# A change to a kernel

A Trainium2 kernel in Tile. Each change is traced through the code before it is run; then its result is given, and at the end why.

## The inputs

From the reference program:

~~~python
D_MODEL = 2048
BATCH = 1
SEQ = 256
DEPTH = 1
DEC_BATCH = 8
DEC_SEQ = 4
PAST_LEN = 2048
PAGE_SIZE = 128
LRU_WIDTH = D_MODEL // 2
LRU_BLOCKS = 8
LRU_BS = LRU_WIDTH // LRU_BLOCKS
LRU_C = 8.0
CONV_W = 4
GLA_HEADS = 4
GLA_DK = D_MODEL // 4 // GLA_HEADS
GLA_DV = D_MODEL // 2 // GLA_HEADS
GLA_RANK = 16
GLA_TAU = 16.0
GLA_CHUNK = 64
MLSTM_HEADS = 4
MLSTM_WIDTH = D_MODEL // 2
MLSTM_DH = MLSTM_WIDTH // MLSTM_HEADS
MLSTM_QKV_BS = 4
MLSTM_NB = MLSTM_WIDTH // MLSTM_QKV_BS
MLSTM_CHUNK = 64
D_FF = 4 * D_MODEL
N_BRANCH = 3
EPS = 1e-6
SPLIT_SIZES = (LRU_WIDTH, GLA_HEADS * GLA_DK, GLA_HEADS * GLA_DK, GLA_HEADS * GLA_DV, GLA_RANK,
               GLA_HEADS * GLA_DV, MLSTM_WIDTH, MLSTM_WIDTH, 2 * MLSTM_HEADS, N_BRANCH * D_MODEL)
D_IN = (LRU_WIDTH + 2 * GLA_HEADS * GLA_DK + 2 * GLA_HEADS * GLA_DV + GLA_RANK
        + 2 * MLSTM_WIDTH + 2 * MLSTM_HEADS + N_BRANCH * D_MODEL)
kernel_name = 'hybrid_rglru_gla_mlstm_decoder_step'
~~~

The reference program's inputs, by name, type and shape:

~~~text
x_prompt: float32 [1, 256, 2048]
x_sample: float32 [8, 4, 2048]
c_prompt: float32 [1, 2048]
c_sample: float32 [8, 2048]
state_lru_h: float32 [1, 8, 1024]
state_lru_conv: float32 [1, 8, 3, 1024]
state_gla: float32 [1, 8, 4, 128, 256]
state_mlstm_C: float32 [1, 8, 4, 256, 256]
state_mlstm_n: float32 [1, 8, 4, 256]
state_mlstm_m: float32 [1, 8, 4]
state_mlstm_conv: float32 [1, 8, 3, 1024]
w_ada: float32 [1, 2048, 12288]
b_ada: float32 [1, 12288]
g_norm1: float32 [1, 2048]
g_norm2: float32 [1, 2048]
w_in: float32 [1, 2048, 12312]
lru_conv_w: float32 [1, 4, 1024]
lru_conv_b: float32 [1, 1024]
lru_w_a: float32 [1, 8, 128, 128]
lru_b_a: float32 [1, 1024]
lru_w_x: float32 [1, 8, 128, 128]
lru_b_x: float32 [1, 1024]
lru_lam: float32 [1, 1024]
gla_w_g2: float32 [1, 16, 512]
gla_b_g: float32 [1, 512]
gla_g_norm: float32 [1, 256]
ml_conv_w: float32 [1, 4, 1024]
ml_conv_b: float32 [1, 1024]
ml_w_q: float32 [1, 256, 4, 4]
ml_w_k: float32 [1, 256, 4, 4]
ml_w_v: float32 [1, 256, 4, 4]
ml_b_if: float32 [1, 8]
ml_g_norm: float32 [1, 256]
w_br_lru: float32 [1, 1024, 2048]
w_br_gla: float32 [1, 1024, 2048]
w_br_ml: float32 [1, 1024, 2048]
w_out: float32 [1, 2048, 2048]
w_ff1: float32 [1, 2048, 8192]
w_ff2: float32 [1, 8192, 2048]
g_final: float32 [2048]
~~~

## The kernel

This version passes the check below. Parts that the changes do not touch are left out, as marked.

~~~python
import math
from contextlib import ExitStack, nullcontext
import concourse.bass as bass
import concourse.tile as tile
from concourse import mybir
from concourse._compat import with_exitstack
F32 = mybir.dt.float32
F32R = mybir.dt.float32r
AF = mybir.ActivationFunctionType
ALU = mybir.AluOpType
AX = mybir.AxisListType
P = 128
D = 2048
KT = D // P
NP = 256
NB = 8
TS = 4
NS = NB * TS
N = NP + NS
EPS = 1e-6
BIG = 3.4028235e38
SH1, SC1, GT1, SH2, SC2, GT2 = range(6)
# ... lines 23 to 37 left out
B_LRU, B_Q, B_GATE, B_MX, B_MO, B_MG = 0, 2, 6, 8, 10, 12
@with_exitstack
def trunk(ctx, tc, io):
    nc = tc.nc
    PSUM = bass.MemoryType.PSUM
    V, S, G, T, Q = nc.vector, nc.scalar, nc.gpsimd, nc.tensor, nc.sync
    cp = ctx.enter_context(tc.tile_pool(name="cp", bufs=1))
    big = ctx.enter_context(tc.tile_pool(name="big", bufs=1))
    wp = ctx.enter_context(tc.tile_pool(name="wp", bufs=3))
    sp = ctx.enter_context(tc.tile_pool(name="sp", bufs=2))
    pm = ctx.enter_context(tc.tile_pool(name="pm", bufs=4, space=PSUM))
# ... lines 49 to 54 left out
    def nm(s):
        uid[0] += 1
        return f"{s}_{uid[0]}"
# ... lines 58 to 65 left out
    def sc(shape, tag, bufs=2):
# ... lines 67 to 69 left out
    G.dma_start(par, io["par"])
# ... lines 71 to 77 left out
    ones = cp.tile([P, P], F32, tag="ones", name="ones")
    V.memset(ones, 1.0)
# ... lines 80 to 83 left out
    def t288(dt=F32):
        return sp.tile([P, N], dt, tag="t288", name=nm("t288"), bufs=5)
# ... lines 86 to 90 left out
    def head_bcast(p, r, w=N):
        def f(h):
            T.matmul(p[:, 0:w], ident[:, 32 * h:32 * h + 1].to_broadcast([P, P]), r[:, 0:w], start=True, stop=True)
        return f
    at = {"raw": (None,), "hi": (None,), "lo": (None,), "n": 0}
    bufs = {"raw": 3, "hi": 3, "lo": 3}
    def weight_tile(kind):
        i = at[kind][at["n"] % len(at[kind])]
        dt = F32 if kind == "raw" else F32R
        if i is None:
            return wp.tile([P, 1024], dt, tag=kind, name=nm(kind), bufs=bufs[kind])
        if i == "st":
            return sp.tile([P, 1028], dt, tag="st", name=nm("st"), bufs=2)[:, 0:1024]
        return flat(slot(i, dt))[:, 0:1024]
    def weight_tiles():
        at["n"] += 1
        return [weight_tile(n) for n in ("raw", "hi", "lo")]
    def stream(w, blk, act, kt, evac, g0=0, width=512, ahead=True, k0=0, kg=2, behind=None):
        nm_t = width // P
        pss = [pm.tile([P, 512], F32, tag="mm", name=nm("mm")) for _ in range(nm_t)]
        for g in range(k0 // kg, kt // kg):
            with tc.high_priority() if ahead else nullcontext():
                raw, hi, lo = (t.rearrange("p (k m) -> p k m", k=kg) for t in weight_tiles())
                Q.dma_start(raw, w[blk, g0 + g].rearrange("p (k m) -> p k m", k=kg))
                pace["hi"] = S.activation(hi, raw, AF.Copy)
                with tc.issue_after(behind.ins) if behind and g == 0 else nullcontext():
                    pace["lo"] = V.tensor_tensor(out=lo, in0=raw, in1=hi.bitcast(F32), op=ALU.subtract)
            def part(m, kk, i):
                k = kg * g + kk
                ps, ms = pss[m][:, :N], slice(m * P, (m + 1) * P)
                xh, xl = act(k)
                w, x = ((hi, xh), (hi, xl), (lo, xh))[i]
                pace["last"] = T.matmul(ps, w[:, kk, ms], x, start=k == k0 and i == 0, stop=k == kt - 1 and i == 2)
            if behind and g == 0:
                for i in range(3):
                    for kk in range(kg):
                        for m in range(nm_t):
                            with tc.issue_after(pace["last"].ins) if pace["last"] else nullcontext():
                                part(m, kk, i)
                yield
                continue
            for m in range(nm_t):
                for kk in range(kg):
                    for i in range(3):
                        part(m, kk, i)
                if g == kt // kg - 1:
                    with tc.high_priority():
                        evac(m, pss[m][:, :N])
            yield
    pace = {"every": (), "n": 0, "last": None}
    def every(p, skip=0):
        pace.update(every=p.split(), n=-skip)
    def run(gen):
        for _ in gen:
            if pace["every"]:
                if pace["n"] >= 0:
                    step(pace["every"][pace["n"] % len(pace["every"])])
                pace["n"] += 1
            for g in list(side):
                with tc.high_priority(), ExitStack() as behind:
                    for e in ("last", "lo", "hi", "prod"):
                        behind.enter_context(tc.issue_after(pace[e].ins))
                    if next(g, side) is side:
                        side.remove(g)
    side = []
    def beside(g):
        side.append(g)
        return g
    def finish(g):
        while g in side:
            if next(g, side) is side:
                side.remove(g)
    ct, th9 = (t288()[:, 0:KT * 9].rearrange("p (k c) -> p k c", k=KT) for _ in range(2))
    Q.dma_start(ct, io["ct"])
    S.activation(th9, ct, AF.Tanh, scale=0.5)
    V.scalar_tensor_tensor(th9, th9, 1.0, ct, ALU.add, ALU.mult)
    silc = cp.tile([P, KT * 9 + 23], F32, tag="silc", name="silc")
    V.memset(silc[:, KT * 9:], 0.0)
    V.tensor_scalar(silc[:, 0:KT * 9].rearrange("p (k c) -> p k c", k=KT), th9, 0.5, None, ALU.mult)
    mod = cp.tile([P, 6, KT, 9], F32, tag="mod", name="mod")
    modf = mod.rearrange("p j k c -> p (j k c)")
    bada = Pm("bada").rearrange("p (j k) -> p j k", j=6)
    def by_feature(ps, h, n):
        t = t288()[:, 0:n]
        V.transpose(t, ps[:, 256 * h:256 * h + n])
        return t.rearrange("p (m c) -> p m c", c=32)
    slots = {"ids": (None,), "n": 1, "queue": Q}
    halves_of = {}
    def raw_tile():
        i = slots["ids"][slots["n"] % len(slots["ids"])]
        slots["n"] += 1
        if i is None:
            return [ring.tile([P, 2048], F32, tag="ag", name=nm("ag"))]
        if i in ("xh", "xl"):
            if i not in halves_of:
                halves_of[i] = flat(big.tile([P, KT, N], F32, tag=i, name=nm(i)))[:, 0:4096].rearrange("p (i m) -> p i m", i=2), [0, 1]
            t, turn = halves_of[i]
            turn.reverse()
            return [t[:, turn[0]]]
        if i == "st":
            return [sp.tile([P, 1028], F32, tag="st", name=nm("st"), bufs=2)[:, 0:1024] for _ in range(2)]
        return [flat(slot(i))[:, 0:2048]]
    def cond_product(name, load, each, cols, stat, finish):
        acc_ = []
        def products(raw, q):
# ... lines 196 to 206 stand in the diff
        def end():
            hs = range(-(-cols // 1024))
            with tc.high_priority():
                pvs = [by_feature(acc_[0], h, min(256, cols // 4 - 256 * h)) for h in hs]
            for h in hs:
                with tc.high_priority():
                    finish(h, pvs[h])
        n = KT // each
        for q in range(n):
            def ld(q=q):
                raw = raw_tile()
# ... lines 218 to 246 stand in the diff
                        io["win"][B_Q:B_Q + nb, k // 2, :, 512 * (k % 2):512 * (k % 2) + 512].rearrange("b p m -> p b m"))
        def add(h, o):
            n = o.shape[1]
            while h and shifts[0] in side:
                yield
            for m in range(n):
                d = dst[h][:, m, 0:NP]
                V.tensor_scalar(d, d, o[:, m, 0:1], None, ALU.add)
                yield
            d = smp(dst[h])[:, 0:n]
            G.tensor_tensor(out=d, in0=d, in1=o[:, :, 1:9].unsqueeze(3).to_broadcast([P, n, NB, TS]), op=ALU.add)
        def end(h, pv):
            o = sc([P, 8, 9], "cor")[:, 0:pv.shape[1]]
            V.tensor_copy(o, pv[:, :, 0:9])
            shifts.append(beside(add(h, o)))
        return cond_product("cor", load, 1, 512 * nb, lambda k: modf[:, (SH1 * KT + k) * 9:(SH1 * KT + k) * 9 + 32], end)
    done = set()
# ... lines 264 to 271 stand in the diff
        for k in (GT1, SH2, SC2, GT2):
            yield from ada(k)
    left = units()
    also = {}
    def load_one():
        u = next(left, None)
        if u:
            held.append((u[0], u[1](), u[2], u[3]))
    def visit(n=99):
        for _ in range(min(n, len(held))):
            name, raw, products, end = held.pop(0)
            products(raw)
            if end:
                end()
                done.add(name)
    def step(cs):
# ... lines 288 to 296 stand in the diff
        while n not in done:
            if not held:
                load_one()
            visit()
    def sumsq(ps, x, k, s):
        if k == 0:
            S.activation(s, x, AF.Square)
            return
        sq = t288()
        pace["sq"] = S.activation(sq, x, AF.Square)
        if k < KT - 3:
            G.tensor_tensor(out=s, in0=s, in1=sq, op=ALU.add)
            sq = s
        elif k == KT - 3:
            pair.append(sq)
        elif k == KT - 2:
            V.tensor_tensor(out=sq, in0=sq, in1=pair.pop(), op=ALU.add)
# ... lines 314 to 319 stand in the diff
            V.transpose(t, src)
            c = sc([P, N // 32], "rsc", 1)
            S.activation(c, t[:, 0:N:32], AF.Sqrt, **ka)
            V.reciprocal(c, c)
            V.transpose(r.rearrange("p (a b) -> p a b", b=32), c.unsqueeze(2).to_broadcast([P, N // 32, 32]))
        return r
    def rstd_of(ps):
        return inv_sqrt(row("lf"), ps[:, :N], bias=eps, scale=1.0 / D)
    def smp(a):
        return a[..., NP:N].rearrange("p k (b t) -> p k b t", b=NB)
    def split(dst_h, dst_l, src):
        n = src.shape[1]
        step = 2 if len(src.shape) == 3 else n
        for a in range(0, n, step):
            r = slice(a, min(a + step, n))
            S.activation(dst_h[:, r], src[:, r], AF.Copy)
            V.tensor_tensor(out=dst_l[:, r], in0=src[:, r], in1=dst_h[:, r].bitcast(F32), op=ALU.subtract)
    def halves(a, b):
        return lambda k: a[:, k, :] if k < 8 else b[:, k - 8, :]
# ... lines 339 to 345 stand in the diff
    def act1(k):
        return xh[:, k, :], xl[:, k, :]
    win = io["win"]
    def to_slot(dst, base):
# ... lines 350 to 359 stand in the diff
            pace["sum"] = T.matmul(ps[:, :N], ones, sq, start=u == 0, stop=False)
        with tc.issue_after(pace["sum"].ins):
            visit(1)
    qk, vv = slot(8), slot(9)
    def pair_of(k):
        t = (xa, xb)[k // 8]
        return t[:, k % 8:k % 8 + 2, :], slice(k, k + 2)
    def samples(x, r, kind, op):
        xs, h = x[:, :, NP:N], xh[:, r, NP:N]
        V.tensor_tensor(out=smp(x), in0=smp(x), in1=mod[:, kind, r, 1:9].unsqueeze(3).to_broadcast([P, 2, NB, TS]), op=op)
        V.tensor_copy(h, xs)
        return V.tensor_tensor(out=xl[:, r, NP:N], in0=xs, in1=h.bitcast(F32), op=ALU.subtract)
    def scale(k, order=None):
        def then(i):
            if order is not None:
                order[i.ins.engine] = i
            return i
        def now(e):
            return tc.issue_after(order[e].ins) if order and e in order else nullcontext()
        x, r = pair_of(k)
        A, W = mybir.EngineType.Activation, mybir.EngineType.DVE
        with now(W):
            then(samples(x, r, SC1, ALU.mult))
        for i in range(2):
            f = mod[:, SC1, k + i, 0:1]
            with now(A):
                then(S.activation(xh[:, k + i, 0:NP], x[:, i, 0:NP], AF.Copy, scale=f))
            with now(W):
                l = then(V.scalar_tensor_tensor(xl[:, k + i, 0:NP], x[:, i, 0:NP], f, xh[:, k + i, 0:NP].bitcast(F32), ALU.mult, ALU.subtract))
        return l
    def normalise(k):
        x, r = pair_of(k)
        for i in range(2):
            V.scalar_tensor_tensor(x[:, i, 0:NP], x[:, i, 0:NP], mod[:, SC1, k + i, 0:1], rs[:, 0:NP], ALU.mult, ALU.mult)
        V.tensor_tensor(out=x[:, :, NP:N], in0=x[:, :, NP:N], in1=rs[:, NP:N].unsqueeze(1).to_broadcast([P, 2, NS]), op=ALU.mult)
    def shift(k):
        x, r = pair_of(k)
        samples(x, r, SH1, ALU.add)
        for i in range(2):
            f = mod[:, SH1, k + i, 0:1]
            S.activation(xh[:, k + i, 0:NP], x[:, i, 0:NP], AF.Identity, bias=f)
            V.scalar_tensor_tensor(xl[:, k + i, 0:NP], x[:, i, 0:NP], f, xh[:, k + i, 0:NP].bitcast(F32), ALU.add, ALU.subtract)
    def add_slot(dst, base):
        def f(m, p):
            d = dst[:, base + m, :]
            V.tensor_tensor(out=d, in0=d, in1=p, op=ALU.add)
        return f
    def by_rstd(dst, base):
        d = dst[:, base:base + 4, :]
# ... lines 409 to 446 stand in the diff
            if k != 8:
                yield
# ... lines 449 to 473 stand in the diff
    def conv_tile(x, y, w, b, m):
        S.activation(y[:, m, 0:NP], x[:, m, 0:NP], AF.Identity, bias=b[:, m:m + 1], scale=w[:, m, 3:4])
        for j in (2, 1, 0):
            s = 3 - j
            V.scalar_tensor_tensor(y[:, m, s:NP], x[:, m, 0:NP - s], w[:, m, j:j + 1], y[:, m, s:NP], ALU.mult, ALU.add)
    def conv(x, y, w, b, state, cout, scr, tiles=range(8)):
        w = w.rearrange("p (k j) -> p k j", k=8)
        f = flat(scr)
        xp = f[:, 0:448].rearrange("p (k b j) -> p k b j", k=8, b=NB)
        acc = f[:, 448:704].rearrange("p (k b t) -> p k b t", k=8, b=NB)
        tmp = f[:, 704:960].rearrange("p (k b t) -> p k b t", k=8, b=NB)
        co = f[:, 960:1176].rearrange("p (k j) -> p k j", k=8)
        G.dma_start(f[:, 1176:1368], io[state])
# ... lines 487 to 489 left out
        for j in range(4):
            wj = w[:, :, j:j + 1].unsqueeze(3).to_broadcast(bc)
            if j == 0:
                G.tensor_tensor(out=acc, in0=xp[:, :, :, 0:4], in1=wj, op=ALU.mult)
                G.tensor_tensor(out=acc, in0=acc, in1=b.unsqueeze(2).unsqueeze(3).to_broadcast(bc), op=ALU.add)
# ... lines 495 to 499 left out
        G.dma_start(io[cout], co)
# ... lines 501 to 503 left out
    def lru():
# ... lines 505 to 509 left out
        e, s, z, a_ = (sc([P, 8], f"lam{i}", 1) for i in range(4))
        S.activation(e, lam, AF.Abs)
        S.activation(e, e, AF.Exp, scale=-1.0)
        V.tensor_scalar(s, e, 2.0, None, ALU.add)
        V.reciprocal(s, s)
        V.tensor_tensor(out=s, in0=s, in1=e, op=ALU.mult)
        V.tensor_tensor(out=z, in0=s, in1=s, op=ALU.mult)
# ... lines 517 to 522 left out
        V.tensor_tensor(out=a_, in0=a_, in1=s, op=ALU.mult)
        ls = sc([P, 8], "lam4", 1)
        V.tensor_scalar(ls, lam, 0.0, None, ALU.min)
        V.scalar_tensor_tensor(ls, a_, -2.0, ls, ALU.mult, ALU.add)
        ls2, ls4 = sc([P, 8], "lam5", 1), sc([P, 8], "lam6", 1)
        V.tensor_scalar(ls2, ls, 2.0, None, ALU.mult)
        V.tensor_scalar(ls4, ls, 4.0, None, ALU.mult)
        hb = sc([P, 2, 8], "hb", 1)
        V.tensor_scalar(hb[:, 0, :], Pm("ba"), 0.5, None, ALU.mult)
        V.tensor_scalar(hb[:, 1, :], Pm("bx"), 0.5, None, ALU.mult)
        while not whole_x:
# ... lines 534 to 537 left out
        G.dma_start(flat(wax)[:, 0:2048], io["lruw"])
        yield from conv(lx, uc, Pm("lcw"), Pm("lcb"), "lst", "o_lconv", slot(1), range(4, 8))
        thr, thi, tt = slot(5), slot(0), slot(1)
        aa = thr
        ps = {}
        for n in range(8 + 2):
            if n >= 2:
                i = n - 2
                for j, t in ((0, thr), (1, thi)):
                    S.activation(t[:, i, :], ps.pop((i, j))[:, :N], AF.Tanh, bias=hb[:, j, i:i + 1], scale=0.5)
                S.activation(tt[:, i, :], thr[:, i, :], AF.Tanh, bias=ls2[:, i:i + 1], scale=ls2[:, i:i + 1])
                S.activation(aa[:, i, :], thr[:, i, :], AF.Exp, bias=ls4[:, i:i + 1], scale=ls4[:, i:i + 1])
            if n < 8:
                for j, w in ((0, wa), (1, wx)):
                    ps[n, j] = misc()
                    T.matmul(ps[n, j][:, :N], w[:, n, :], uc[:, n, :], start=True, stop=True)
            yield
        for h in range(4):
            S.activation(tt[:, 2 * h:2 * h + 2], tt[:, 2 * h:2 * h + 2], AF.Sqrt, scale=-0.25)
        yield
        for h in range(4):
            r = slice(2 * h, 2 * h + 2)
# ... lines 560 to 563 left out
        st = sc([P, 8, NB], "lh0", 1)
        V.tensor_tensor(out=st, in0=aa[:, :, NP:N:TS], in1=Pm("h0").rearrange("p (k b) -> p k b", k=8), op=ALU.mult)
        V.tensor_tensor(out=thi[:, :, NP:N:TS], in0=thi[:, :, NP:N:TS], in1=st, op=ALU.add)
# ... lines 567 to 569 left out
        for h in range(8):
            r = slice(h * N, (h + 1) * N)
# ... lines 572 to 574 left out
        ho = sc([P, 8, 9], "lho", 1)
        G.tensor_copy(ho[:, :, 0:1], hh[:, :, NP - 1:NP])
        G.tensor_copy(ho[:, :, 1:9], hh[:, :, NP + 3:N:TS])
        G.dma_start(io["o_lh"], ho)
        ylru.extend([slot(0, F32R), slot(1, F32R)])
        for h in range(4):
            r = slice(2 * h, 2 * h + 2)
# ... lines 582 to 585 left out
    with tc.issue_after(pace["hi"].ins):
# ... lines 587 to 589 left out
    for b in range(2):
        run(stream(win, B_LRU + b, act1, KT, to_slot(lx, 4 * b)))
        if b == 0:
            lru_ = beside(lru())
            wn = sp.tile([P, 1028], F32, tag="st", name=nm("st"), bufs=2)[:, 0:512].rearrange("p (k c) -> p k c", k=KT)
            Q.dma_start(wn, io["wsm"].rearrange("p (k c) -> p k c", k=KT))
    whole_x.append(lx)
    drain("cor")
    visit()
    every("")
    sm = cp.tile([P, N], F32, tag="sm", name="sm")
    with tc.high_priority(), tc.issue_after(pace["prod"].ins):
        p = misc()
        for i in range(4):
            for n, t in enumerate((xh, xl)):
# ... lines 605 to 616 left out
    slots.update(ids=(6, 7, "st", None), n=0)
# ... lines 618 to 620 left out
        S.activation(tmp, p, AF.Abs, bias=bias)
# ... lines 622 to 631 left out
        V.tensor_tensor(out=dst, in0=src.unsqueeze(1).to_broadcast([P, 4, NS]), in1=C("head").unsqueeze(2).to_broadcast([P, 4, NS]), op=ALU.mult)
# ... lines 633 to 644 left out
        V.tensor_tensor(out=dst[1], in0=src, in1=dst[0].bitcast(F32), op=ALU.subtract)
# ... lines 646 to 659 left out
        V.tensor_tensor(out=dst, in0=t[0], in1=t[1], op=ALU.add)
# ... lines 661 to 667 left out
        V.tensor_tensor(out=t[:, 1], in0=r, in1=t[:, 0].bitcast(F32), op=ALU.subtract)
# ... lines 669 to 674 left out
        V.tensor_tensor(out=z[:, a], in0=z[:, a], in1=p[:, :N].unsqueeze(1).to_broadcast([P, 2, N]), op=ALU.mult)
# ... lines 676 to 682 left out
    def gla():
# ... lines 684 to 699 left out
        V.tensor_tensor(out=g_cs[:, 0:4], in0=g_cs[:, 0:4], in1=ee[:, 0:4], op=ALU.subtract)
# ... lines 701 to 710 left out
        V.tensor_tensor(out=dp, in0=csp[:, :, :, 63:64].to_broadcast([P, 4, 4, 64]), in1=csp, op=ALU.subtract)
        css, ds_ = smp(cs), smp(d_)
        V.tensor_tensor(out=ds_, in0=css[:, :, :, 3:4].to_broadcast([P, 4, NB, TS]), in1=css, op=ALU.subtract)
# ... lines 714 to 721 left out
        S.activation(d_, d_, AF.Exp, scale=TAU)
        kd = kk_[:, 0:4, :]
        V.tensor_tensor(out=kd, in0=ke, in1=d_, op=ALU.mult)
        yield
        V.tensor_tensor(out=ke, in0=ke, in1=ee[:, 4:8], op=ALU.mult)
# ... lines 727 to 748 left out
        V.tensor_tensor(out=asb, in0=p[:, P:P + NS], in1=C("slo"), op=ALU.max)
# ... lines 750 to 779 left out
        for h in range(5):
            if h < 4:
                st = sp.tile([P, 1028], F32, tag="st", name=nm("st"), bufs=2)[:, 0:1024].rearrange("p (c e) -> p c e", c=4)
# ... lines 783 to 814 left out
        sq = [bb[:, h * N:h * N + N] for h in range(4)]
# ... lines 816 to 825 left out
        def load(n):
            tiles[n] = sp.tile([P, 1028], F32, tag="st", name=nm("st"), bufs=2)
            G.dma_start(tiles[n][:, 0:1024], io["gla"][n])
# ... lines 829 to 897 left out
    def merge(br, y, w):
        for b in range(4):
# ... lines 900 to 921 left out
            def ev(m, p):
# ... lines 923 to 935 left out
    slots.update(ids=(None, 7), n=0)
# ... lines 937 to 953 left out
        S.activation(rt, rt, AF.Exp, scale=-1.0)
        S.activation(rt, rt, AF.Ln, bias=1.0)
        yield
        V.tensor_tensor(out=lf, in0=lf, in1=rt, op=ALU.subtract)
        V.tensor_tensor_scan(gc, one, lf, 0.0, ALU.mult, ALU.add)
        yield
        V.tensor_tensor(out=ar, in0=ar, in1=gc, op=ALU.subtract)
# ... lines 961 to 964 left out
        V.tensor_tensor(out=rt[:, NP:N:TS], in0=ar[:, NP:N:TS], in1=m0, op=ALU.max)
# ... lines 966 to 968 left out
        V.tensor_tensor(out=gm, in0=gc, in1=mr, op=ALU.add)
# ... lines 970 to 975 left out
        S.activation(xr, gm, AF.Exp, scale=-1.0)
# ... lines 977 to 980 left out
        V.tensor_tensor(out=bt(rt[:, NP:N]), in0=bt(ar[:, NP:N]), in1=mrs[:, :, 3:4].to_broadcast([P, NB, TS]), op=ALU.subtract)
# ... lines 982 to 985 left out
        V.tensor_tensor(out=bt(srow[:, 2, :]), in0=m0.unsqueeze(2).to_broadcast([P, NB, TS]), in1=mrs, op=ALU.subtract)
# ... lines 987 to 991 left out
        V.tensor_tensor(out=srow, in0=srow, in1=eye.unsqueeze(1).to_broadcast([P, 3, NS]), op=ALU.mult)
        scol = sc([P, 3], "scol", 1)
        V.tensor_reduce(out=scol, in_=srow, axis=AX.X, op=ALU.add)
        csm = sc([P, 4, NB], "csm", 1)
        V.tensor_tensor(out=csm, in0=csr.unsqueeze(1).to_broadcast([P, 4, NB]), in1=C("hsel").unsqueeze(2).to_broadcast([P, 4, NB]), op=ALU.mult)
# ... lines 997 to 1007 left out
        gates_.update(mr=mr, xr=xr, scol=scol, csb=csb, col=col)
# ... lines 1009 to 1015 left out
    def mlstm():
# ... lines 1017 to 1030 left out
        V.tensor_tensor(out=w4, in0=Pm("wk4").rearrange("p (n c d) -> p n c d", n=8, c=4),
                        in1=Pm("wq").rearrange("p (n d) -> p n d", n=8).unsqueeze(2).to_broadcast([P, 8, 4, 4]), op=ALU.mult)
        V.tensor_reduce(out=wqk, in_=w4, axis=AX.X, op=ALU.add)
# ... lines 1034 to 1096 left out
        S.activation(psb, psb, AF.Exp, scale=-1.0)
        V.tensor_tensor(out=psb, in0=psb, in1=C("smask"), op=ALU.mult)
# ... lines 1099 to 1112 left out
        V.tensor_tensor(out=qt.rearrange("p (h i) -> p h i", h=4), in0=p[:, 0:256].rearrange("p (h i) -> p h i", h=4),
                        in1=cib.unsqueeze(2).to_broadcast([P, 4, 2 * NS]), op=ALU.mult)
        V.transpose(e0[:, 2048:2304], qt)
        V.tensor_tensor(out=psb, in0=psb, in1=pc[:, 0:NS], op=ALU.mult)
# ... lines 1117 to 1121 left out
        for h in range(4):
# ... lines 1123 to 1140 left out
                cst = sp.tile([P, 1028], F32, tag="st", name=nm("st"), bufs=2)
# ... lines 1142 to 1157 left out
            if h == 3:
                p = misc()
                for t, (a, b) in enumerate(((0, 256), (256, 384))):
                    for i in range(4):
                        T.matmul(p[32 * i:32 * i + 32, P * t:256], ones[:, 0:32], e0[:, 384 * i + a:384 * i + b],
# ... lines 1163 to 1170 left out
        vn = sc([P, 4, NB], "csm", 1)
        V.tensor_tensor(out=vn, in0=C("head").unsqueeze(2).to_broadcast([P, 4, NB]), in1=C("bcol").unsqueeze(1).to_broadcast([P, 4, NB]), op=ALU.mult)
# ... lines 1173 to 1175 left out
        pnb = sc([P, 4, 2, NB], "pnb", 1)
        s9 = flat(slot(9))
        mn = sc([P, 2], "gn5", 1)
        V.tensor_scalar(mn, Pm("mn"), 0.5, None, ALU.mult)
        sq = [row(n) for n in ("ar", "mr", "rt", "rr")]
# ... lines 1181 to 1190 left out
        def load(n):
            i = n % 4
            tiles[n] = sp.tile([P, 1028], F32, tag="st", name=nm("st"), bufs=2) if i < 2 else s9[:, 1028 * (i - 2):1028 * (i - 1)]
            G.dma_start(tiles[n], io["mC"][n])
# ... lines 1195 to 1198 left out
        def inter(n):
# ... lines 1200 to 1209 left out
            if q == 0:
                for j in range(4):
                    c = slice(64 * j, 64 * j + 64 + j // 3)
                    T.matmul(po[32 * j:32 * j + 32, c], psb[:, h], vs[:, c], start=False, stop=False, skip_group_check=True)
            if q == 3:
                pos[h] = sc([P, 257], "os", 1)
                S.copy(pos[h], po[:, 0:257])
        def update(n):
            h, q = n // 4, n % 4
            s4 = tiles[n].rearrange("p (b d e) -> p b d e", b=2, d=2)
            for i in range(2):
                b = 2 * q + i
                pu = misc().rearrange("p (d e) -> p d e", d=2)
                for d in range(2):
                    T.matmul(pu[:, d], kp[:, h, d * P:(d + 1) * P], vxs[h][:, b, :], start=True, stop=True)
                for d in range(2):
                    s = s4[:, i, d, 0:256]
                    V.scalar_tensor_tensor(s, s, csb[:, h, b:b + 1], pu[:, d], ALU.mult, ALU.add)
                s = s4[:, i, :, 256]
                V.scalar_tensor_tensor(s, s, csb[:, h, b:b + 1], pnb[:, h, :, b], ALU.mult, ALU.add)
        def store(n):
            S.dma_start(io["o_C_s"][n], tiles[n])
        def gather(h):
            gather_tokens(nT, h, pos[h])
            p = misc()
            r = slice(32 * h, 32 * h + 32)
            T.matmul(p[r, 0:NS], pos[h][:, 256:257].to_broadcast([P, NS]), eye, start=True, stop=True)
            V.tensor_copy(den[r, NP:N], p[r, 0:NS])
        def head(h):
            squares(sq[h], nT[:, 2 * h:2 * h + 2])
# ... lines 1240 to 1243 left out
        def do(s, f, *a):
            at.setdefault(s, []).append(lambda: f(*a))
        def pair(k):
# ... lines 1247 to 1254 left out
        for h in range(4):
            e = pair(2 * h + 1)
            do(e + (3 if h < 3 else 2), gather, h)
            do(e + (4 if h < 3 else 3), head, h)
        for k in range(8):
            s = pair(k)
            do(s, inter, 2 * k)
            do(s, inter, 2 * k + 1)
            for i in range(2):
                n = 2 * k + i
                do(s + i, update, n)
                do(s + i + 1, store, n)
                do(s + i - 3, load, n)
        for h in range(1, 4):
            do(pair(2 * h) - 3, values, h, 0)
            do(pair(2 * h) - 1, values, h, 1)
        def last():
# ... lines 1272 to 1274 left out
        def roots():
            r = row("gc")
            V.scalar_tensor_tensor(r, head_sums(sq), 1.0 / 256, den, ALU.mult, ALU.add)
            rs.extend(row_parts(slot(2, F32R), inv_sqrt(r, r)))
        do(e + 3, last)
        do(e + 4, roots)
        yield from steps(at)
        while not mos:
            yield
        mo = mos[0]
        y = slot(8, F32R), slot(9, F32R)
        for h in range(4):
            a = slice(2 * h, 2 * h + 2)
            V.scalar_tensor_tensor(nT[:, a], mo[:, a], 1.0, nT[:, a], ALU.add, ALU.mult)
            scaled_rows(y, nT, rs, h)
            yield
        yml.extend(y)
# ... lines 1292 to 1298 stand in the diff
        def ev_mo(m, p, b=b):
            S.activation(mo[:, 4 * b + m, :], p, AF.Tanh, scale=0.5)
        run(stream(win, B_MO + b, act1, KT, ev_mo))
    mos.append(mo)
    visit()
    slots.update(ids=(None, "st", 5), n=0)
    every("L L L V . . .", skip=6)
    merge(2, yml, io["wbm"])
    visit()
    slots.update(ids=(None, "st", 8, 9, "xh", "xh", "xl", "xl", "xh", "xh", None, "st", 8, 9), n=0)
    every("L L L L L L . V ." + " L L ." * 4 + 20 * " .", skip=6)
    x2 = (slot(4), slot(5))
    for i in range(4):
        S.dma_start(x2[i // 2][:, 4 * (i % 2):4 * (i % 2) + 4, :], io["x"][:, 4 * i:4 * i + 4, :])
    pss = longp()
    ssum = row("gc")
    def act_m(k):
        return mrg[k // 8][:, k % 8, :], mrg[2 + k // 8][:, k % 8, :]
    def resid(x, z, kind, k):
        V.scalar_tensor_tensor(x[:, 0:NP], z[:, 0:NP], mod[:, kind, k, 0:1], x[:, 0:NP], ALU.mult, ALU.add)
        t = sc([P, NS], "rs_t", 2)
        bc = [P, NB, TS]
        V.tensor_tensor(out=t.rearrange("p (b t) -> p b t", b=NB), in0=z[:, NP:N].rearrange("p (b t) -> p b t", b=NB),
                        in1=mod[:, kind, k, 1:9].unsqueeze(2).to_broadcast(bc), op=ALU.mult)
        V.tensor_tensor(out=x[:, NP:N], in0=x[:, NP:N], in1=t, op=ALU.add)
    xf = (slot(6), slot(7))
    def scaled(b):
        x, f = (t[b // 2][:, 4 * (b % 2):4 * (b % 2) + 4, :] for t in (x2, xf))
        for i in range(4):
            G.tensor_scalar(f[:, i, 0:NP], x[:, i, 0:NP], mod[:, SC2, 4 * b + i, 0:1], None, ALU.mult)
        G.tensor_tensor(out=smp(f), in0=smp(x), in1=mod[:, SC2, 4 * b:4 * b + 4, 1:9].unsqueeze(3).to_broadcast([P, 4, NB, TS]), op=ALU.mult)
    for b in range(4):
        def ev_o(m, p, b=b):
            k = 4 * b + m
            x = x2[k // 8][:, k % 8, :]
            resid(x, p, GT1, k)
            if k == KT - 1:
                with tc.high_priority(), tc.issue_after(pace["last"].ins):
                    visit(4)
                with tc.issue_after(pace["prod"].ins):
                    sumsq(pss, x, k, ssum)
                with tc.high_priority(), tc.issue_after(pace["sum"].ins):
                    visit()
            else:
                sumsq(pss, x, k, ssum)
            if k == KT - 4:
                S.activation(sc([P, 1], "warm", 1), ssum[:, 0:1], AF.Sqrt)
        if b == 3:
            drain(SC2)
            for i in range(3):
                scaled(i)
        run(stream(io["wout"], b, act_m, KT, ev_o))
    every("")
    scaled(3)
    rs = rstd_of(pss)
    xh2 = big.tile([P, KT, N], F32R, tag="xh", name="xh2")
    xl2 = big.tile([P, KT, N], F32R, tag="xl", name="xl2")
    with tc.high_priority():
        for k in range(KT):
            f = row(("ar", "mr")[k % 2])
            E = V if k < 2 else G
            h, l, sh = xh2[:, k, :], xl2[:, k, :], mod[:, SH2, k, 0:1]
# ... lines 1361 to 1363 left out
            E.tensor_tensor(out=fs, in0=fs, in1=mod[:, SH2, k, 1:9].unsqueeze(2).to_broadcast([P, NB, TS]), op=ALU.add)
# ... lines 1365 to 1368 left out
    pss = None
    def ff1(hb):
        hh, hl = slot(hb % 2, F32R), slot(2 + hb % 2, F32R)
        for b in range(2):
            def ev(m, p, b=b):
                r = t288()
# ... lines 1375 to 1378 left out
            run(stream(io["wf1"], 2 * hb + b, ahead=hb + b > 0, act=lambda k: (xh2[:, k, :], xl2[:, k, :]), kt=KT, evac=ev))
        return hh, hl
    def ff2(hb, h):
        for b in range(4):
            def ev(m, p, b=b):
                k = 4 * b + m
                a = facc[k // 8][:, k % 8, :]
                if hb == 0:
                    S.copy(a, p)
                    return
                x = x2[k // 8][:, k % 8, :]
                if hb < 7:
                    V.tensor_tensor(out=a, in0=a, in1=p, op=ALU.add)
                    if hb == 6:
# ... lines 1393 to 1399 stand in the diff
    h = ff1(0)
    at.update(raw=(None, None, 8))
    slots.update(ids=(9, None, "st"), n=0)
    every("L . . L . . L . . . . . V" + 7 * " .")
    for hb in range(8):
        hn = ff1(hb + 1) if hb < 7 else None
        if hb == 6:
            drain(GT2)
        if hb == 7:
            pss = longp()
            ssum = row("gc")
        ff2(hb, h)
        h = hn
    with tc.issue_after(pace["sq"].ins):
        for k in range(12, 14):
            x = x2[1][:, k - 8, :]
            S.activation(x, x, AF.Copy, scale=Pm("gf")[:, k:k + 1])
    rs = rstd_of(pss)
    for i, (a, b) in enumerate(((0, 1), (1, 3), (3, 6), (6, 8), (8, 11), (11, 14), (14, 16))):
        t = x2[a // 8][:, a % 8:(b - 1) % 8 + 1, :]
        with tc.high_priority():
            if b <= 14:
                V.tensor_tensor(out=t, in0=t, in1=rs.unsqueeze(1).to_broadcast([P, b - a, N]), op=ALU.mult)
# ... lines 1423 to 1426 left out
            (Q, S)[i % 2].dma_start(io["o_y"][:, a:b, :], t)
OUTS = {"o_y": (P, KT, N), "o_lh": (P, 8, 9), "o_lconv": (P, 8, 27), "o_mconv": (P, 8, 27), "o_gla_p": (P, 4, 256),
        "o_gla_s": (8, P, 1024), "o_C_p": (2, P, 1028), "o_C_s": (16, P, 1028), "o_m": (P, 9)}
def _consts():
    import numpy as np
    p = np.arange(P)
    f = np.float32
    c = {}
    i = np.arange(NS)
    c["bcol"] = (p[:, None] % 32) // TS == np.arange(NB)[None]
# ... lines 1437 to 1440 left out
    c["slo"] = np.where(sm, -BIG, 0.0)
    gm = (p[:, None] // 64 == p[None] // 64) & (p[:, None] <= p[None])
    c["glo"] = np.where(gm, -BIG, 0.0)
    c["causal"] = p[:, None] <= p[None]
    c["bdm"] = np.repeat((p[:, None] // 4 == np.arange(32)[None])[:, :, None], 4, 2).reshape(P, 128)
    c["hsel"] = p[:, None] == 32 * np.arange(4)[None]
    c["head"] = p[:, None] // 32 == np.arange(4)[None]
    c["half"] = p[:, None] // 64 == np.arange(2)[None]
    return np.concatenate([np.asarray(c[n], dtype=f) for n, _ in CONSTS], 1)
def kernel(**inputs):
    import numpy as np
    import concourse.bacc as _bacc
    from concourse.bass_utils import run_bass_kernel_spmd as _run
    I = {k: np.asarray(v) for k, v in inputs.items()}
    def pack(w, width=512):
        k, m = w.shape
        n = 1024 // width
        return np.ascontiguousarray(w.reshape(k // (n * P), n, P, m // width, width).transpose(3, 0, 2, 1, 4)).reshape(
            m // width, k // (n * P), P, 1024)
    def fm(v):
        v = v.reshape(v.shape[:-1] + (-1, P))
        return np.moveaxis(np.moveaxis(v, -1, 0), -1, 1)
    def flat(v):
        return v.reshape(v.shape[0], -1)
    wi = I["w_in"][0]
    win = np.concatenate([wi[:, 0:3072], wi[:, 3088:6160], wi[:, 6168:]], 1)
    wsm = np.concatenate([wi[:, 6160:6168].reshape(D, 2, 4).transpose(0, 2, 1).reshape(D, 8), wi[:, 3072:3088], np.zeros((D, 8), np.float32)], 1)
    c = np.concatenate([I["c_prompt"], I["c_sample"]], 0)
    def rows(v):
        return np.repeat(np.moveaxis(v, -1, 0), 32, 0).reshape(P, -1)
    bif = I["ml_b_if"][0]
    p = {
        "lcw": fm(I["lru_conv_w"][0]), "lcb": fm(I["lru_conv_b"][0]), "mcw": fm(I["ml_conv_w"][0]), "mcb": fm(I["ml_conv_b"][0]),
        "ba": fm(I["lru_b_a"][0]), "bx": fm(I["lru_b_x"][0]), "lam": fm(I["lru_lam"][0]),
        "g1": fm(I["g_norm1"][0]), "g2": fm(I["g_norm2"][0]), "gf": fm(I["g_final"]), "bg": fm(I["gla_b_g"][0]),
        "gn": fm(I["gla_g_norm"][0]), "mn": fm(I["ml_g_norm"][0]), "bada": fm(I["b_ada"][0]),
        "h0": fm(I["state_lru_h"][0]),
        "bi": rows(bif[0:4]), "bf": rows(bif[4:8]), "m0": rows(I["state_mlstm_m"][0]),
    }
    for n in "qkv":
        p["w" + n] = I["ml_w_" + n][0].reshape(8, P, 4).transpose(1, 0, 2)
    p["wk4"] = np.repeat(I["ml_w_k"][0].reshape(-1, 16), 4, 0).reshape(8, P, 16).transpose(1, 0, 2)
    par = np.concatenate([flat(p[n]) for n, _ in PARAMS], 1)
    x = np.concatenate([I["x_prompt"].reshape(NP, D), I["x_sample"].reshape(NS, D)], 0)
    mC = np.concatenate([I["state_mlstm_C"][0], I["state_mlstm_n"][0][..., None]], -1)
    arrays = {
# ... lines 1487 to 1493 stand in the diff
        "gla": np.ascontiguousarray(I["state_gla"][0].reshape(2, 4, 4, P, 256).transpose(2, 0, 3, 1, 4)).reshape(8, P, 1024),
        "mC": np.ascontiguousarray(mC.reshape(4, 2, 4, 2, P, 257).transpose(2, 0, 4, 1, 3, 5)).reshape(16, P, 1028),
    }
    nc = _bacc.Bacc("TRN2", target_bir_lowering=False, num_devices=1)
    io = {}
    for n, a in arrays.items():
        io[n] = nc.dram_tensor(n, a.shape, F32, kind="ExternalInput").ap()
    for n, s in OUTS.items():
        io[n] = nc.dram_tensor(n, s, F32, kind="ExternalOutput").ap()
    with tile.TileContext(nc, schedule_with_timeline_sim=True) as tc:
        trunk(tc, io)
    r = _run(nc, [arrays], core_ids=[0]).results[0]
    y = r["o_y"].transpose(2, 1, 0).reshape(N, D)
    lh = r["o_lh"].transpose(2, 1, 0).reshape(9, 1024)
    def convs(o):
        o = o.transpose(2, 1, 0).reshape(27, 1024)
        return o[0:3].reshape(1, 1, 3, 1024), o[3:].reshape(1, NB, 3, 1024)
    plc, slc = convs(r["o_lconv"])
    pmc, smc = convs(r["o_mconv"])
    gp = r["o_gla_p"].transpose(1, 0, 2).reshape(1, 1, 4, P, 256)
    gs = r["o_gla_s"].reshape(4, 2, P, 4, 256).transpose(1, 3, 0, 2, 4).reshape(1, NB, 4, P, 256)
    cp = r["o_C_p"].reshape(2, P, 2, 2, 257).transpose(0, 2, 3, 1, 4).reshape(1, 1, 4, 256, 257)
    cs = r["o_C_s"].reshape(4, 4, P, 2, 2, 257).transpose(1, 3, 0, 4, 2, 5).reshape(1, NB, 4, 256, 257)
    m = r["o_m"][::32].transpose(1, 0)
    c_ = np.ascontiguousarray
    return (c_(y[:NP].reshape(1, NP, D)), c_(y[NP:].reshape(NB, TS, D)),
            c_(lh[0:1].reshape(1, 1, 1024)), c_(plc), c_(gp), c_(cp[..., :256]), c_(cp[..., 256]), c_(m[0:1].reshape(1, 1, 4)), c_(pmc),
            c_(lh[1:].reshape(1, NB, 1024)), c_(slc), c_(gs), c_(cs[..., :256]), c_(cs[..., 256]), c_(m[1:].reshape(1, NB, 4)), c_(smc))
~~~

## The check

Each version is built for the chip and then run in the instruction-level simulator with its race detector on. The run must end, and the outputs must be finite and agree with the reference within bounds. A version can fail by a data race, a semaphore race, a deadlock, NaN or inf, wrong values, a read of memory that it has not written, or a refusal by the build. The simulator fills memory that was never written with NaN and refuses most reads of bytes that still belong to an earlier tile. Tile gives a tile its slot at its first write; tiles of one tag take their slots in the order in which the code first writes them, while other ready work may be reordered; a deadlock over slots is found when the kernel is built.

## Change 1, to the kernel above

~~~diff
--- before.py
+++ after.py
@@ -196,11 +196,13 @@
             if not acc_:
                 acc_.append(pa.tile([P, 512], F32, tag="pa", name=nm("pa")))
             ps = acc_[0]
-            w = cols // len(raw)
             for i in range(each):
                 k = each * q + i
-                for h, r in enumerate(raw):
-                    v = r[:, w * i:w * i + w].rearrange("p (m j f) -> p j m f", j=4, f=32)
+                n = each // len(raw)
+                views = [raw[i // n][:, cols * (i % n):cols * (i % n) + cols]] if n else raw
+                w = cols // len(views)
+                for h, v in enumerate(views):
+                    v = v.rearrange("p (m j f) -> p j m f", j=4, f=32)
                     for j in range(4):
                         pace["prod"] = T.matmul(ps[32 * j:32 * j + 32, h * w // 4:(h + 1) * w // 4], stat(k), v[:, j],
                                                 start=k == 0 and h == 0, stop=k == KT - 1, skip_group_check=True)
@@ -218,29 +220,39 @@
                 load(raw, q)
                 return raw
             yield name, ld, lambda raw, q=q: products(raw, q), end if q == n - 1 else None
-    def ada_finish(kind):
+    def ada_finish(kind, n=8):
         def finish(h, pv):
-            o = mod[:, kind, 8 * h:8 * h + 8, :]
-            V.tensor_tensor(out=o, in0=pv[:, :, 0:9], in1=bada[:, kind, 8 * h:8 * h + 8].unsqueeze(2).to_broadcast([P, 8, 9]), op=ALU.add)
+            r = slice(n * h, n * h + n)
+            o = mod[:, kind, r, :]
+            V.tensor_tensor(out=o, in0=pv[:, :, 0:9], in1=bada[:, kind, r].unsqueeze(2).to_broadcast([P, n, 9]), op=ALU.add)
             if kind in (SC1, SC2):
                 gg = Pm("g1" if kind == SC1 else "g2")
-                V.scalar_tensor_tensor(o, o, 1.0, gg[:, 8 * h:8 * h + 8].unsqueeze(2).to_broadcast([P, 8, 9]), ALU.add, ALU.mult)
+                V.scalar_tensor_tensor(o, o, 1.0, gg[:, r].unsqueeze(2).to_broadcast([P, n, 9]), ALU.add, ALU.mult)
         return finish
-    wada = io["wada"]
+    wada = {k: io["wada"][i] for i, k in enumerate((SH1, GT1, SH2, SC2, GT2))}
     def silu_c(k):
         return silc[:, 9 * k:9 * k + 32]
     def ada(kind):
         def load(raw, k):
             if len(raw) == 2:
                 for h in range(2):
-                    slots["queue"].dma_start(raw[h], wada[kind, h, k])
+                    slots["queue"].dma_start(raw[h], wada[kind][h, k])
             else:
-                slots["queue"].dma_start(raw[0].rearrange("p (h m) -> p h m", h=2), wada[kind, :, k].rearrange("h p m -> p h m"))
+                slots["queue"].dma_start(raw[0].rearrange("p (h m) -> p h m", h=2), wada[kind][:, k].rearrange("h p m -> p h m"))
         return cond_product(kind, load, 1, 2048, silu_c, ada_finish(kind))
     def ada_half(name, kind, h):
         def load(raw, q):
-            slots["queue"].dma_start(raw[0].rearrange("p (k m) -> p k m", k=2), wada[kind, h, 2 * q:2 * q + 2].rearrange("k p m -> p k m"))
+            for i, r in enumerate(raw):
+                n = 2 // len(raw)
+                a = 2 * q + n * i
+                slots["queue"].dma_start(r.rearrange("p (k m) -> p k m", k=n), wada[kind][h, a:a + n].rearrange("k p m -> p k m"))
         return cond_product(name, load, 2, 1024, silu_c, lambda _, pv: ada_finish(kind)(h, pv))
+    def ada_quarter(name, h):
+        def load(raw, q):
+            n = 2048 // len(raw)
+            for i, r in enumerate(raw):
+                Q.dma_start(r, io["wsc"][h, q, :, n * i:n * i + n])
+        return cond_product(name, load, 4, 512, silu_c, lambda _, pv: ada_finish(SC1, 4)(h, pv))
     def shift_product(dst, nb):
         def load(raw, k):
             slots["queue"].dma_start(raw[0][:, 0:512 * nb].rearrange("p (b m) -> p b m", b=nb),
@@ -264,8 +276,8 @@
     held = []
     shifts = []
     def units():
-        yield from ada_half("sc0", SC1, 0)
-        yield from ada_half("sc", SC1, 1)
+        for h in range(4):
+            yield from ada_quarter(f"sc{h}", h)
         yield from ada_half("sh0", SH1, 0)
         yield from ada_half("sh1", SH1, 1)
         yield from shift_product((qk, vv), NPRE)
@@ -288,9 +300,9 @@
         for c in cs:
             if c == "L":
                 load_one()
-            elif c == "V":
+            elif c in "VF":
                 with tc.high_priority(), tc.issue_after(pace["last"].ins):
-                    visit()
+                    visit(4 if c == "F" else 99)
             elif c in also:
                 also[c]()
     def drain(n):
@@ -314,6 +326,17 @@
         if k in (KT - 4, KT - 2, KT - 1):
             pace["sum"] = T.matmul(ps[:, :N], ones, sq, start=k == KT - 4, stop=k == KT - 1)
     pair = []
+    def sumsq_last(ps, x, k, s):
+        sq = s if k == 0 else t288()
+        pace["sq"] = S.activation(sq, x, AF.Square)
+        if 0 < k < KT - 4:
+            G.tensor_tensor(out=s, in0=s, in1=sq, op=ALU.add)
+        else:
+            pair.append(sq)
+        if k == KT - 1:
+            with tc.issue_after(pace["last"].ins):
+                for i, q in enumerate(pair):
+                    T.matmul(ps[:, :N], ones, q, start=i == 0, stop=i == 4)
     def inv_sqrt(r, src, **ka):
         with tc.high_priority():
             t = t288()
@@ -339,7 +362,7 @@
     xa, xb = slot(0), slot(1)
     xin = halves(xa, xb)
     for i in range(2):
-        S.dma_start(xa[:, 4 * i:4 * i + 4, :], io["x"][:, 4 * i:4 * i + 4, :])
+        S.dma_start(xa[:, 2 * i:2 * i + 2, :], io["x"][:, 2 * i:2 * i + 2, :])
     xh = big.tile([P, KT, N], F32R, tag="xh", name="xh1")
     xl = big.tile([P, KT, N], F32R, tag="xl", name="xl1")
     ps = longp()
@@ -350,10 +373,10 @@
         def f(m, p):
             S.copy(dst[:, base + m, :], p)
         return f
-    slots.update(ids=(2, 3, 4, 5, 6, 7, None, 9), n=0)
-    for u in range(8):
+    slots.update(ids=(2, 3, 4, 5, 6, 7, None, "st"), n=0)
+    for u in range(4):
         load_one()
-    for u in range(8):
+    for u in range(4):
         sq = t288()
         S.activation(sq, xin(u), AF.Square)
         with tc.issue_after(pace["prod"].ins) if u else nullcontext():
@@ -409,38 +432,39 @@
         V.tensor_tensor(out=d, in0=d, in1=rs.unsqueeze(1).to_broadcast([P, 4, N]), op=ALU.mult)
         yield
     def more_x():
-        i = len(xs_)
-        xs_.append(Q.dma_start(xb[:, 4 * i:4 * i + 4, :], io["x"][:, 8 + 4 * i:12 + 4 * i, :]))
+        k = 4 * len(xs_) + 4
+        xs_.append(Q.dma_start((xa, xb)[k // 8][:, k % 8:k % 8 + 4, :], io["x"][:, k:k + 4, :]))
     def norm_part():
-        for k in range(4 * len(sums), 4 * len(sums) + 4):
-            if k == 0:
-                with tc.issue_after(pace["hi"].ins):
-                    S.activation(ssq, xb[:, k, :], AF.Square)
-                continue
-            sq = t288()
+        for k in range(2 * len(sums) + 4, 2 * len(sums) + 6):
+            sq = ssq if k == 4 else t288()
             with tc.issue_after(pace["hi"].ins):
-                S.activation(sq, xb[:, k, :], AF.Square)
-            V.tensor_tensor(out=ssq, in0=ssq, in1=sq, op=ALU.add)
+                S.activation(sq, xin(k), AF.Square)
+            if k > 4:
+                V.tensor_tensor(out=ssq, in0=ssq, in1=sq, op=ALU.add)
         sums.append(0)
-    def second_half():
-        while len(sums) < 2:
+    def next_scales():
+        for h in range(1, 4):
+            while f"sc{h}" not in done:
+                yield
+            for k in (4 * h, 4 * h + 2):
+                scale(k)
+                yield
+    def first_shifts():
+        while len(sums) < 6:
             yield
         with tc.issue_after(pace["last"].ins):
             T.matmul(ps[:, :N], ones, ssq, start=False, stop=True)
         inv_sqrt(rs, ps[:, :N], bias=eps, scale=1.0 / D)
-        while "sc" not in done:
-            yield
-        for k in range(8, KT, 2):
-            scale(k)
-            yield
+        finish(scales)
         for k in range(0, KT, 2):
             normalise(k)
             yield
-        while "sh0" not in done:
-            yield
-        for k in range(0, 8, 2):
-            shift(k)
-            yield
+            if k == 6:
+                while "sh0" not in done:
+                    yield
+                for j in range(0, 8, 2):
+                    shift(j)
+                    yield
     def last_shifts():
         for k in range(8, KT, 2):
             shift(k)
@@ -449,25 +473,24 @@
     xs_, sums = [], []
     ssq, rs = row("rr"), row("lf")
     also.update(X=more_x, N=norm_part)
-    slots.update(ids=(2, 3, 4, 5, 6, 7, None), n=0)
     chain = {}
     with tc.high_priority():
         ready = scale(0, chain)
-        for k in range(2, 8, 2):
-            scale(k, chain)
+        scale(2, chain)
     G.tensor_copy(con[:, 0:1], mod[:, SC1, 0, 0:1])
     G.dma_start(con, io["con"])
-    every(". L X L LV LN XL LV LN LV L L L LV L L LLV L L L LV L L LLV")
-    pre = beside(second_half())
-    for h in range(2):
+    every("L L L LX V L LN LXN L FL LXN LLN FNL LN LL L FL L L FLL LL L FL LL")
+    scales = beside(next_scales())
+    pre = beside(first_shifts())
+    for k0, k1 in ((0, 4), (4, 8), (8, KT)):
         for b in range(NPRE):
-            ev = (add_slot if h else to_slot)((qk, vv)[b // 2], 4 * (b % 2))
-            run(stream(win, B_Q + b, act1, 8 + 8 * h, ev, k0=8 * h, behind=None if h or b else ready))
-            if h:
+            ev = (add_slot if k0 else to_slot)((qk, vv)[b // 2], 4 * (b % 2))
+            run(stream(win, B_Q + b, act1, k1, ev, k0=k0, behind=None if k0 or b else ready))
+            if k1 == KT:
                 beside(by_rstd((qk, vv)[b // 2], 4 * (b % 2)))
     finish(pre)
-    every("L L L L . V")
-    slots.update(ids=(5, 6, 7, None, 0, 3), n=0, queue=G)
+    every("L FL L L . V" + " L L L L . V" * 3)
+    slots.update(ids=(5, 3, 6, 7, None, 0), n=0, queue=G)
     rest = beside(last_shifts())
     for b in range(NPRE, 4):
         run(stream(win, B_Q + b, act1, KT, to_slot((qk, vv)[b // 2], 4 * (b % 2))))
@@ -1292,7 +1315,7 @@
     mos = []
     ml_ = beside(mlstm())
     merge(1, ygla, io["wbg"])
-    slots.update(ids=(None, 8), n=0)
+    slots.update(ids=(None, 8), n=0, queue=Q)
     every("L L . V" + 12 * " .", skip=11)
     mo = slot(3)
     for b in range(2):
@@ -1393,7 +1416,7 @@
                         resid(x, a, GT2, k)
                     return
                 resid(x, p, GT2, k)
-                sumsq(pss, x, k, ssum)
+                sumsq_last(pss, x, k, ssum)
                 if k < KT - 4:
                     S.activation(x, x, AF.Copy, scale=Pm("gf")[:, k:k + 1])
             run(stream(io["wf2"], b, lambda k: (h[0][:, k, :], h[1][:, k, :]), 8, ev, g0=4 * hb))
@@ -1487,7 +1510,8 @@
         "lst": np.ascontiguousarray(flat(fm(I["state_lru_conv"][0]))), "mst": np.ascontiguousarray(flat(fm(I["state_mlstm_conv"][0]))),
         "wg2": np.tile(np.pad(I["gla_w_g2"][0], ((8, 8), (0, 0))), (4, 1)),
         "x": np.ascontiguousarray(fm(x)), "ct": np.ascontiguousarray(fm(c)), "par": np.ascontiguousarray(par), "con": _consts(),
-        "wada": np.ascontiguousarray(I["w_ada"][0].reshape(KT, P, 6, 2, 1024).transpose(2, 3, 0, 1, 4)), "win": pack(win), "wsm": np.ascontiguousarray(wsm.reshape(KT, P, 32).transpose(1, 0, 2)).reshape(P, 512),
+        "wada": np.ascontiguousarray(I["w_ada"][0].reshape(KT, P, 6, 2, 1024)[:, :, [SH1, GT1, SH2, SC2, GT2]].transpose(2, 3, 0, 1, 4)),
+        "wsc": np.ascontiguousarray(I["w_ada"][0].reshape(4, 4, P, 6, 4, 512)[:, :, :, SC1].transpose(3, 0, 2, 1, 4)).reshape(4, 4, P, 2048), "win": pack(win), "wsm": np.ascontiguousarray(wsm.reshape(KT, P, 32).transpose(1, 0, 2)).reshape(P, 512),
         "lruw": np.ascontiguousarray(np.concatenate([I["lru_w_a"][0], I["lru_w_x"][0]], 0).transpose(1, 0, 2)).reshape(P, 2048),
         "wbl": pack(I["w_br_lru"][0]), "wbg": pack(I["w_br_gla"][0]), "wbm": pack(I["w_br_ml"][0]),
         "wout": pack(I["w_out"][0]), "wf1": pack(I["w_ff1"][0]), "wf2": pack(I["w_ff2"][0]),
~~~

### Trace

1. The diff, hunk by hunk.
- `products`: the moving views now depend on `each` and `len(raw)`; PSUM tag `pa`.
- `ada_finish` takes `n`. `wada` becomes a dict over five kinds. `ada_half` accepts two-part raws. `ada_quarter` is new and reads `wsc`.
- `units`: four SC1 quarters replace two halves.
- `step`: new letter `F`, which is `visit(4)`.
- `sumsq_last`: five matmuls from `pair`, tag `t288`.
- First x DMA: only tiles 0..3. `slots` ids get "st" in place of 9. The sum loop covers 4 tiles.
- `more_x`, `norm_part`, `next_scales`, `first_shifts`: x tiles 4..15 arrive, are squared and scaled during the streams.
- Streams run over K ranges (0,4), (4,8), (8,16) with a new `every` pattern.
- Later slot ids change, `queue=Q` is added, and the host arrays `wada` and `wsc` change.

2. Views in `products`.
- each=4, one raw: n=4, view i is `raw[0][:, 512*i:512*i+512]`, w=512, output columns 0:128.
- each=4 on "st": n=2, `raw[i//2][:, 512*(i%2):...]`, matching the load with n=1024.
- each=2 on "st": n=1, `raw[i]`, 1024 wide.
- each=1, two raws: n=0, `views = raw`, w=1024, as before.
- In `end` with cols=512: one h, `by_feature(...,128)` gives [P,4,32], and `ada_finish(SC1, 4)` writes `mod[:, SC1, 4h:4h+4]`. Shapes agree.

3. Host arrays. `reshape(4,4,P,6,4,512)[:,:,:,SC1]` has axes (q,i,p,h,m); transposed (3,0,2,1,4) it is (h,q,p,i,m), so `wsc[h,q]` holds k=4q+i at column 512*i, which is what `products` reads. The `wada` list order SH1, GT1, SH2, SC2, GT2 equals the dict's enumeration.

4. Does `shift_product` ever land on "st", whose parts have 1024 columns? The pattern has 24 tokens; yields are NPRE*(2+2+4), so it fits NPRE=3 (the old pattern also has 24 for 3*(4+4)). The letters L total 28; with the first 4 loads that is 32 = 16 quarters + 8 + 8. So the first `shift_product` load comes after `slots.update(ids=(5, 3, 6, 7, None, 0), ...)`, which has no "st".

5. Could `finish(scales)` or `finish(pre)` spin for ever? Token by token (t0 first):
- t0..t3 load sc1; t4 `V` completes sc1.
- t5..t8 load sc2; t9 `F` completes it.
- t9..t11 load sc3; t12 `F` completes it.
- sh0 loads run t12..t18. t16 `F` takes four of five held; t19 `F` takes the last four, so "sh0" is done.
- `sums` reaches 6 at t13 (N at t6, t7, t10, t11, t12, t13).

Every awaited name is set before `finish(pre)`, so both loops end.

6. Are xh tiles written before the streams read them? Range (0,4) uses tiles 0..3 from `scale(0, chain)` and `scale(2, chain)`. Range (4,8) starts tracing after t5's side work. `run` performs `step` and then the side generators, so after t4 `next_scales` sees "sc1" and does `scale(4)`; after t5 it does `scale(6)`. Both precede the first k=4 matmul. X at t3 has loaded `xa[:, 4:8]`, since `k = 4 * len(xs_) + 4` is 4. No unwritten read here.

7. What does `scale` leave in x for the later sum of squares? `samples(x, r, SC1, ALU.mult)` executes `V.tensor_tensor(out=smp(x), in0=smp(x), in1=mod[:, kind, r, 1:9]..., op=op)`. The 32 sample columns of x are multiplied by SC1 in place. The prompt columns are untouched, because they go to xh through `scale=f`. So for samples the square must be traced before `scale`.

8. Order of the two by tile:
- Tiles 0..3: squared in the `for u in range(4)` loop before `scale(0)`. Correct.
- Tiles 4,5: `scale(4)` after t4; `norm_part` squares `xin(4)` and `xin(5)` at t6 (`range(2*0+4, 2*0+6)`). Scaled first.
- Tiles 6,7: `scale(6)` after t5, squared at t7. Scaled first.
- Tiles 8,9: sc2 done at t9, `scale(8)` after t9, squared at t10. Scaled first.
- Tiles 10,11: `scale(10)` after t10, squared at t11. Scaled first.
- Tiles 12,13: `FNL` at t12 squares before the side step does `scale(12)`. Correct.
- Tiles 14,15: squared at t13, `scale(14)` after it. Correct.

9. Does anything rescue tiles 4..11? `S.activation(sq, xin(k), AF.Square)` reads all N columns, samples included. Tile builds its dependencies from the traced order, so the square waits for the in-place multiply and reads x*SC1. No copy of raw x is kept. In the version before, `norm_part` covered only xb, and `second_half` began with `while len(sums) < 2: yield` ahead of any `scale(8)`; that gate is gone from `next_scales`, which waits on `sc{h}` alone.

10. Effect. `ssq` goes by the ones matmul into `ps`, then `inv_sqrt(rs, ...)`; `normalise` multiplies the sample columns by `rs[:, NP:N]`, and `by_rstd` also uses rs. Half of the 16 tiles enter each sample token's mean square with the factor ((1+s)*g1)^2 in place of 1. The number is finite and positive, only wrong, unless SC1 were all ones. The sample outputs (conv states, C, GLA, y) inherit it; prompt columns stay right.

11. Remaining places. In `sumsq_last`, `pair` is s plus tiles 12..15, five entries, `stop=i == 4`; four of the five `t288` buffers are held until the matmuls. Reuse of slot 0 for loads comes after `finish(pre)`, when xa's last shifts are traced, and `last_shifts` touches only xb. The body of `slot`, `longp` and some of the pool sizes are left out.

12. Weighing. Nothing found blocks the build or hangs the run. The sum of squares over already scaled sample columns of tiles 4..11 is fixed by trace order and so holds on every schedule. The forecast is a run that ends with finite but wrong sample outputs.

Verdict before the run: it gives wrong values (chance of passing: 5 in 100).

### Result

The version read memory that it had not written, or went out of bounds.

~~~text
RuntimeError: Attempt to read data for sbuf tensor mod_99 (id: 13) accessed memory that's uninitialized
~~~

## Trying a fix

The message names `mod_99`, the tile `mod`, but no line or column. Per step 5, "sh0" ends at t19; the eight sh1 loads then run t19 to t23, while t22's `F` visits only four. Four stay held, so `mod[:, SH1, 8:16]` is unwritten. `last_shifts` has no gate: after the next pattern's first token, `L`, it traces `shift(8)` and `shift(10)`, which read it; only the second token, `FL`, completes "sh1". The new `every` lines set this off, as the old pattern visited everything. `last_shifts` must wait for "sh1". A like missing wait, found in steps 7 to 9, squares tiles 4 to 11 after `scale`. The scales must wait for their squares, and the first two `N` must move to t4 and t5, before the range (4, 8).

~~~diff
--- before.py
+++ after.py
@@ -448,4 +448,6 @@
                 yield
             for k in (4 * h, 4 * h + 2):
+                while 2 * len(sums) + 4 <= k:
+                    yield
                 scale(k)
                 yield
@@ -467,4 +469,6 @@
                     yield
     def last_shifts():
+        while "sh1" not in done:
+            yield
         for k in range(8, KT, 2):
             shift(k)
@@ -480,5 +484,5 @@
     G.tensor_copy(con[:, 0:1], mod[:, SC1, 0, 0:1])
     G.dma_start(con, io["con"])
-    every("L L L LX V L LN LXN L FL LXN LLN FNL LN LL L FL L L FLL LL L FL LL")
+    every("L L L LX VN LN L LX L FL LXN LLN FNL LN LL L FL L L FLL LL L FL LL")
     scales = beside(next_scales())
     pre = beside(first_shifts())
~~~

"sh1" is done at the second token, so all shifts are traced by the fourth, before `B_Q + 3` reads tile 8 in its fifth group. Scales of tiles 4, 6, 8, 10, 12 and 14 follow t4, t5, t10, t11, t12 and t13, each after its square and before its first matmul. `sums` still reaches 6 at t13, so no wait spins. The left-out slot bodies remain a risk, but a smaller one. Chance of passing: 83 in 100.

The patched version passed the check.

The run confirms that the `sh1` wait ends the refused read and that no new wait spins; the patched version was not run on a chip. The patch cures the fault by tracing the write before its readers. The wait gives up one token of early shifting. The token counts take `NPRE` as 3; its line is left out, and the 24 tokens of the pattern fit that value. The moved `N` and the `sums` wait mend the order of squares and scales, but their need for this check is not proven.

## Why change 1 failed

The deciding rule is the check's own: bytes of a tile that no traced write precedes may not be read by instructions such as those of `shift`. Tile orders a read only after writes traced before it, so a generator that reads a block of `mod` has to be traced after the visit that writes it, whether by its own wait on the name in `done` or by an order that the calling code fixes, as `drain` does.

Before the change these lines were safe because the old pattern's last token, `LLV`, visited all that was held.

A chip would be harmed: by the traced order tiles 8 to 11 take a shift from stale bytes.

The trace in hindsight. Step 5 followed visits only for the names that loops await and stopped at t19, so it never asked who reads `mod[:, SH1, 8:16]` without awaiting anything. Step 11 dismissed that reader with "`last_shifts` touches only xb", which is false: `shift` also reads `mod` and writes `xh` and `xl`. Step 6's reading of `run`, with `step` before the side generators, carried into the next pattern, would have shown it.

Step 12's forecast of a run that ends therefore fell; its "Nothing found blocks the build or hangs the run" did not cover an unwritten read.

The order found in steps 7 to 9 is a separate matter. The first run stopped before it compared outputs, and the patched version changes that order, so neither printed run tests the forecast of wrong values. How large the error would be, no printed line says.

To carry over. When work is moved from a visit-all to a counted visit and a pattern is rewritten, carry the count of held units to the pattern's end, and for each block of a buffer find every reader that waits on no `done` name.
